# A change to a kernel

A Trainium2 kernel in Tile for eight cores. Each change is traced through the code before it is run; then its result is given, and at the end why.

## The inputs

From the reference program:

~~~python
D_MODEL = 1024
BATCH = 1
SEQ = 1024
DEPTH = 1
CHUNK = 64
HEAD_DIM = 64
RWKV_WIDTH = D_MODEL // 2
ATT_WIDTH = D_MODEL - RWKV_WIDTH
MIX_WIDTH = RWKV_WIDTH + ATT_WIDTH
RWKV_HEADS = RWKV_WIDTH // HEAD_DIM
ATT_HEADS = ATT_WIDTH // HEAD_DIM
KV_HEADS = 2
GROUP = ATT_HEADS // KV_HEADS
KV_WIDTH = KV_HEADS * HEAD_DIM
WINDOW = 128
WINDOW_CHUNKS = WINDOW // CHUNK
DECAY_LORA = 32
ICLR_LORA = 32
VALUE_LORA = 32
GATE_LORA = 96
D_FF = 2816
CONV_WIDTH = 3
N_ATT_COLS = ATT_WIDTH + 2 * KV_WIDTH
N_RWKV_COLS0 = 3 * RWKV_WIDTH + DECAY_LORA + ICLR_LORA + GATE_LORA
N_RWKV_COLS = N_RWKV_COLS0 + VALUE_LORA
N_IN0 = N_ATT_COLS + N_RWKV_COLS0
N_IN = N_ATT_COLS + N_RWKV_COLS
RMS_EPS = 1e-6
LNX_EPS = 64e-5
NEG_INF = -1e30
kernel_name = "hybrid_rwkv7_swa_sink_convffn_adaln"
~~~

The reference program's inputs, by name, type and shape, before any split over the cores:

~~~text
x: bfloat16 [1, 1024, 1024]
c: bfloat16 [1, 1024]
ada_w: bfloat16 [1, 1024, 6144]
ada_b: bfloat16 [1, 6144]
norm_mix_g: bfloat16 [1, 1024]
norm_ffn_g: bfloat16 [1, 1024]
w_in0: bfloat16 [1024, 2464]
w_in: bfloat16 [0, 1024, 2496]
shift_mu0: bfloat16 [1696]
shift_mu: bfloat16 [0, 1728]
rwkv_w0: bfloat16 [1, 512]
rwkv_w_up: bfloat16 [1, 32, 512]
rwkv_a0: bfloat16 [1, 512]
rwkv_a_up: bfloat16 [1, 32, 512]
rwkv_v0: bfloat16 [0, 512]
rwkv_v_up: bfloat16 [0, 32, 512]
rwkv_g_up: bfloat16 [1, 96, 512]
rwkv_k_k: bfloat16 [1, 512]
rwkv_k_a: bfloat16 [1, 512]
rwkv_r_k: bfloat16 [1, 8, 64]
rwkv_lnx_g: bfloat16 [1, 512]
rwkv_lnx_b: bfloat16 [1, 512]
attn_q_gain: bfloat16 [1, 64]
attn_k_gain: bfloat16 [1, 64]
attn_sinks: bfloat16 [1, 8]
w_out: bfloat16 [1, 1024, 1024]
ffn_w_up: bfloat16 [1, 1024, 5632]
ffn_conv_w: bfloat16 [1, 3, 5632]
ffn_conv_b: bfloat16 [1, 5632]
ffn_w_down: bfloat16 [1, 2816, 1024]
~~~

## The kernel

This version passes the check below. Parts that the changes do not touch are left out, as marked.

~~~python
import math
import ml_dtypes
import numpy as np
import concourse.bass as bass
import concourse.tile as tile
from concourse import mybir
from concourse.libnrt import logical_to_physical_core_id
from concourse.replica_groups import PhysicalAddress, get_dma_mask_from_physical
BF = mybir.dt.bfloat16
F32 = mybir.dt.float32
U8 = mybir.dt.uint8
ACT = mybir.ActivationFunctionType
OP = mybir.AluOpType
GROUPS = [list(range(8))]
E05 = math.exp(-0.5)
REF = 32.0 * E05
NEG = -1e30
def input_shard_spec():
    s = ("core_a", "core_b", "hbm")
    return {
        "x": (None, s, None),
        "ada_w": (None, None, s),
# ... lines 23 to 54 left out
def kernel(tc, ins, outs):
    nc = tc.nc
    V, A, G, T, SP = nc.vector, nc.scalar, nc.gpsimd, nc.tensor, nc.sync
# ... lines 58 to 66 left out
    with es:
        keep = es.enter_context(tc.sbuf_pool(name="keep", bufs=1))
        wp = es.enter_context(tc.sbuf_pool(name="wp", bufs=1))
        ps = es.enter_context(tc.psum_pool(name="ps", bufs=4))
        def after(a, b, kind=mybir.DependencyClass.Sync):
            tc.add_manual_dep(a.ins, b.ins.name, mybir.DependencyInfo(kind, mybir.DependencyReason.DATA), reason="order")
        NOSYNC = mybir.DependencyClass.NoSync
        def bank(dt=F32):
            return ps.tile([128, 512 if dt == F32 else 1024], dt, name="b", tag="b")
        def abank(dt=F32):
            return ps.tile([128, 512 if dt == F32 else 1024], dt, name="a", tag="a", bufs=2)
        def cbank(dt=F32):
            return ps.tile([128, 512 if dt == F32 else 1024], dt, name="c", tag="c", bufs=1)
        def gbank(dt=F32):
            return ps.tile([128, 512 if dt == F32 else 1024], dt, name="g", tag="g", bufs=1)
        p1 = tc.sbuf_pool(name="p1", bufs=1)
        p1p = p1.__enter__()
        pe = tc.sbuf_pool(name="pe", bufs=1, side="right")
        pep = pe.__enter__()
        adaw = pep.tile([128, 8, 768], BF, name="adaw")
        wr = pep.tile([128, 8, 3, 64], BF, name="wr")
        xall = pep.tile([128, 4, 8, 256], BF, name="xall")
        xs = pep.tile([128, 1024], BF, name="xs")
        xsT = pep.tile([128, 8, 128], BF, name="xsT")
        junk = pep.tile([128, 1024], BF, name="junk")
        wl = pep.tile([128, 8, 160], BF, name="wl")
        hown = pep.tile([128, 8, 192], BF, name="hown")
        wa = pep.tile([128, 8, 768], BF, name="wa")
        hT = pep.tile([128, 8, 1088], BF, name="hT")
        xo = p1p.tile([128, 1024], BF, name="xo")
        SP.dma_start(out=xo[:], in_=x[0])
        A.preload_act_table_set("natural_log_exp_and_others")
        crow = p1p.tile([16, 128], BF, name="crow")
        A.dma_start(out=crow[0:8, :], in_=ins["c"][0, :].rearrange("(k p) -> k p", p=128))
        A.dma_start(out=crow[8:16, :], in_=ins["norm_mix_g"][0, :].rearrange("(k p) -> k p", p=128))
        adav = ins["ada_w"][0].rearrange("(k p) n -> p k n", p=128)
        cons = keep.tile([128, 576], BF, name="cons")
        A.dma_start(out=cons[:], in_=cst_d[:])
        adab = p1p.tile([6, 128], BF, name="adab")
        A.dma_start(out=adab[:], in_=ins["ada_b"][0, :].rearrange("(j p) -> j p", p=128))
# ... lines 107 to 110 left out
        def load_wr(m):
            return SP.dma_start(out=wr[:, :, m, :], in_=wv[:, :, bass.ds(pid * 64 + (768 + 512 * m), 64)])
        load_wr(1)
        NR = 8
        prow = p1p.tile([NR, 128], BF, name="prow")
        V.memset(prow[:], 0.0)
        def dup(eng, row, ap, prow=prow):
            return eng.dma_start(out=prow[row:row + 1, :].rearrange("o (t c) -> o t c", t=2),
                          in_=ap.unsqueeze(0).unsqueeze(0).to_broadcast([1, 2, 64]))
        mu = ins["shift_mu0"]
        R_W0, R_A0, R_KK, R_MR, R_MK, R_MV, R_ML, R_MG = range(8)
        R_KA, R_RK, R_LG, R_LB, R_QG, R_KG = range(6)
        prow2 = p1p.tile([6, 128], BF, name="prow2")
        G.dma_start(out=prow[R_MR:R_MR + 3, :].rearrange("m (t c) -> m t c", t=2),
                    in_=mu[0:1536].rearrange("(m c) -> m c", m=3)[:, bass.ds(pid * 64, 64)].unsqueeze(1).to_broadcast([3, 2, 64]))
        dup(G, R_ML, mu[1536:1600])
        G.dma_start(out=prow[R_MG:R_MG + 1, 0:96], in_=mu[1600:1696].unsqueeze(0))
# ... lines 128 to 130 left out
        lup = p1p.tile([128, 2, 64], BF, name="lup")
        V.memset(lup[0:64], 0.0)
        G.dma_start(out=lup[0:32, 0, :], in_=ins["rwkv_w_up"][0])
        G.dma_start(out=lup[32:64, 1, :], in_=ins["rwkv_a_up"][0])
        dup(G, R_W0, ins["rwkv_w0"][0, :])
        dup(G, R_A0, ins["rwkv_a0"][0, :])
        dup(G, R_KK, ins["rwkv_k_k"][0, :])
        ident = cons[:, 0:128]
        oblk = cons[:, 128:256]
        cmat = cons[:, 256:384]
        ones = cons[:, 384:512]
        i64 = cons[:, 512:576]
        ident32 = keep.tile([128, 128], F32, name="ident32")
        V.tensor_copy(out=ident32[:], in_=ident)
        refp = keep.tile([128, 5], F32, name="refp")
        for i, val in enumerate((REF, -REF, 64e-5, 1e-6, 1.0)):
            G.memset(refp[:, i:i + 1], val)
        wb = cbank()
        def warm(n, behind=None):
            for i in range(n):
                t = T.matmul(wb[:], ident, cons[:, 0:512], start=True, stop=True)
                if behind is not None and i == 0:
                    after(t, behind, NOSYNC)
            return t
        pb = abank(BF)
        T.transpose(pb[:, 0:16], crow[:], ident[0:16, 0:16])
        cT = keep.tile([128, 16], F32, name="cT")
        V.tensor_copy(out=cT[:], in_=pb[:, 0:16])
        cth = p1p.tile([128, 8], F32, name="cth")
        A.activation(out=cth[:], in_=cT[:, 0:8], func=ACT.Exp, scale=-1.0)
        V.tensor_scalar(out=cth[:], in0=cth[:], scalar1=1.0, scalar2=None, op0=OP.add)
        V.reciprocal(out=cth[:], in_=cth[:])
        csil = p1p.tile([128, 8], BF, name="csil")
        V.tensor_tensor(out=csil[:], in0=cth[:], in1=cT[:, 0:8], op=OP.mult)
        ss = p1p.tile([128, 1], F32, name="ss")
        A.activation(out=junk[:], in_=xo[:], func=ACT.Square, accum_out=ss[:])
        A.activation(out=ss[:], in_=ss[:], func=ACT.Ln, scale=1.0 / 1024, bias=refp[:, 3:4])
        rst_i = A.activation(out=ss[:], in_=ss[:], func=ACT.Exp, scale=-0.5)
        V.tensor_scalar(out=xs[:], in0=xo[:], scalar1=ss[:, 0:1], scalar2=None, op0=OP.mult)
        pt = bank(BF)
        for k in range(8):
            T.transpose(pt[:, 128 * k:128 * k + 128], xs[:, 128 * k:128 * k + 128], ident)
        V.tensor_copy(out=xsT[:], in_=pt[:].rearrange("p (k t) -> p k t", k=8))
        xoT = keep.tile([128, 8, 130], F32, name="xoT")
        pt = bank(BF)
        for k in range(8):
            xol = T.transpose(pt[:, 128 * k:128 * k + 128], xo[:, 128 * k:128 * k + 128], ident)
        A.copy(out=xoT[:, :, 2:130], in_=pt[:].rearrange("p (k t) -> p k t", k=8))
        pa = abank()
        for j in range(6):
            for k in range(8):
                t_ = T.matmul(pa[:, j:j + 1], adaw[:, k, 128 * j:128 * j + 128], csil[:, k:k + 1],
                              start=(k == 0), stop=(k == 7))
                after(t_, xol, NOSYNC)
        m6 = p1p.tile([128, 6], F32, name="m6")
        V.tensor_copy(out=m6[:], in_=pa[:, 0:6])
        pa2 = abank()
        w1_ = warm(7, T.transpose(pa2[0:6, 0:128], m6[:], ident32[:]))
        m6r = keep.tile([6, 128], F32, name="m6r")
        m6i = V.tensor_tensor(out=m6r[:], in0=pa2[0:6, 0:128], in1=adab[:], op=OP.add)
        pp = abank(BF)
        after(T.transpose(pp[:, 0:NR], prow[:], ident[0:NR, 0:NR]), w1_, NOSYNC)
        prm = keep.tile([128, 32], F32, name="prm")
        V.tensor_copy(out=prm[:, 0:NR], in_=pp[:, 0:NR])
        def P(i):
            return prm[:, i:i + 1]
        V.tensor_scalar(out=prm[:, 16:21], in0=prm[:, R_MR:R_MG + 1], scalar1=-1.0, scalar2=1.0, op0=OP.mult, op1=OP.add)
        M1 = {R_MR: 16, R_MK: 17, R_MV: 18, R_ML: 19, R_MG: 20}
        V.tensor_scalar(out=prm[:, 21:23], in0=prm[:, R_W0:R_A0 + 1], scalar1=0.5, scalar2=None, op0=OP.mult)
        HW0, HA0 = P(21), P(22)
        mall = keep.tile([48, 128], F32, name="mall")
        with tc.collective(replica_groups=GROUPS, shared_outs=[mall[:], xall[:]], sems=5) as cc:
            def gather(q):
                return cc.remote_dma_broadcast_einops(xall[:, q], xsT[:, 2 * q:2 * q + 2, :].rearrange("p k t -> p (k t)"),
                                                      remote_sem=cc.sems[q], repeat="R p f -> S p R f")
# ... lines 206 to 215 left out
        mod = keep.tile([128, 48], F32, name="mod")
        modi = V.tensor_copy(out=mod[:], in_=pm[:, 0:48])
        SH1, SC1, G1, SH2, SC2, G2 = [mod[:, 8 * s:8 * s + 8] for s in range(6)]
        gs1 = keep.tile([128, 8], F32, name="gs1")
        V.scalar_tensor_tensor(out=gs1[:], in0=SC1, scalar=1.0, in1=cT[:, 8:16], op0=OP.add, op1=OP.mult)
        G.memset(hT[:, :, 0:64], 0.0)
        htm = []
        for k in range(8):
            o = hT[:, k, 64:1088].rearrange("p (r t) -> p r t", r=8)
            i = xall[:, k // 2, :, 128 * (k % 2):128 * (k % 2) + 128]
            if k in (3, 5):
                A.activation(out=o, in_=i, func=ACT.Identity, scale=gs1[:, k:k + 1], bias=SH1[:, k:k + 1])
            else:
                htm.append(V.tensor_scalar(out=o, in0=i, scalar1=gs1[:, k:k + 1], scalar2=SH1[:, k:k + 1],
                                           op0=OP.mult, op1=OP.add))
        late = [load_wr(0), load_wr(2)]
        msk = p1p.tile([128, 1024], U8, name="msk")
        late.append(SP.dma_start(out=msk[:], in_=msk_d[:]))
        late.append(SP.dma_start(out=wa[:], in_=wv[:, :, 0:768]))
        late.append(SP.dma_start(out=wl[:, :, 64:160], in_=wv[:, :, 2368:2464]))
        gup = p1p.tile([96, 64], BF, name="gup")
        late.append(SP.dma_start(out=gup[:], in_=ins["rwkv_g_up"][0]))
        amk = p1p.tile([128, 192], BF, name="amk")
        late.append(SP.dma_start(out=amk[:], in_=am_d[bass.ds(pid, 1), :, :].rearrange("o p c -> p (o c)")))
        snk = p1p.tile([128, 8], BF, name="snk")
        late.append(SP.dma_start(out=snk[:], in_=ins["attn_sinks"][0, :].partition_broadcast(128)))
        wout = wp.tile([128, 8, 1024], BF, name="wout")
        late.append(SP.dma_start(out=wout[:], in_=ins["w_out"][0].rearrange("(k p) n -> p k n", p=128)))
        flg = keep.tile([128, 1], F32, name="flg")
        late.append(SP.dma_start(out=flg[:], in_=fl_d[bass.ds(pid, 1), :, :].rearrange("o p c -> p (o c)")))
        cw = ins["ffn_conv_w"]
        frow = keep.tile([128, 2, 128], BF, name="frow")
        V.memset(frow[:], 0.0)
        late.append(SP.dma_start(out=frow[0:44, 0, :], in_=ins["ffn_conv_b"][0, :].rearrange("(f p) -> f p", p=128)))
        late.append(SP.dma_start(out=frow[64:108, 0, :], in_=cw[0, 0, :].rearrange("(f p) -> f p", p=128)))
        late.append(SP.dma_start(out=frow[0:44, 1, :], in_=cw[0, 1, :].rearrange("(f p) -> f p", p=128)))
        late.append(SP.dma_start(out=frow[64:108, 1, :], in_=cw[0, 2, :].rearrange("(f p) -> f p", p=128)))
        g2row = keep.tile([8, 128], BF, name="g2row")
        late.append(SP.dma_start(out=g2row[:], in_=ins["norm_ffn_g"][0, :].rearrange("(k p) -> k p", p=128)))
        for d in late:
            after(d, modi)
        tanh_set = A.preload_act_table_set("exp_and_others")
        after(tanh_set, rst_i, NOSYNC)
        after(V.tensor_copy(out=lup[64:128], in_=lup[0:64]), htm[0], NOSYNC)
        def proj(w_of_k, b, ks, behind=None):
            for k in ks:
                for h in range(2):
                    pl_ = T.matmul(b[64 * h:64 * h + 64, :], w_of_k(k), hT[:, k, 64 + 512 * h:576 + 512 * h],
                                   start=(k == 0), stop=(k == 7))
                    if behind:
                        after(pl_, behind, NOSYNC)
            return pl_
        blkr = (bank(), bank(), bank())
        wlkr = (wl[:, :, 0:64], wr[:, :, 1, :], wr[:, :, 0, :])
        for n, ks in ((0, (0, 1)), (1, (0, 1)), (0, (2, 3)), (1, (2, 3)), (0, (4, 5)), (0, (6, 7)), (1, (4, 5, 6, 7)), (2, range(5))):
            prl = proj(lambda k: wlkr[n][:, k, :], blkr[n], ks)
        vbank = cbank()
        last = [None]
        def shift(b, mi, dt=BF):
            st = p1p.tile([128, 514], BF, name=f"st{mi}", tag="st", bufs=2)
            sti = A.activation(out=st[:, 1:513], in_=b[:], func=ACT.Copy, scale=P(mi))
            if mi == R_MV:
                after(sti, pti, NOSYNC)
            V.memset(st[0:64, 0:1], 0.0)
            V.tensor_copy(out=st[64:128, 0:1], in_=st[0:64, 512:513])
            p = p1p.tile([128, 512], dt, name=f"p{mi}")
            if mi == R_MV:
                return b, st, p
            last[0] = V.scalar_tensor_tensor(out=p[:], in0=b[:], scalar=P(M1[mi]), in1=st[:, 0:512], op0=OP.mult, op1=OP.add)
            return p
        pl = shift(blkr[0], R_ML)
        th = p1p.tile([128, 512], BF, name="th")
# ... lines 288 to 290 left out
        def lora(wi, src):
            b = abank()
            for h in (0, 64):
                lol = T.matmul(b[h:h + 64, :], lup[h:h + 64, wi, :], src[h:h + 64, :], start=True, stop=True)
                after(lol, prl, NOSYNC)
            return b, lol
        pw, _ = lora(0, th)
        pal, lol = lora(1, pl)
        prl = proj(lambda k: wr[:, k, 0, :], blkr[2], (5, 6, 7), lol)
        kkr = p1p.tile([128, 512], BF, name="kkr")
        V.tensor_scalar(out=kkr[:], in0=pk[:], scalar1=P(R_KK), scalar2=None, op0=OP.mult)
        ksq = p1p.tile([128, 512], BF, name="ksq")
        G.tensor_tensor(out=ksq[:], in0=kkr[:], in1=kkr[:], op=OP.mult)
        pn = bank()
        pnl = T.matmul(pn[:], oblk, ksq[:], start=True, stop=True)
        after(pnl, prl, NOSYNC)
        pr = shift(blkr[2], R_MR)
        pp2 = abank(BF)
        after(T.transpose(pp2[:, 0:6], prow2[:], ident[0:6, 0:6]), prl, NOSYNC)
        prm2 = keep.tile([128, 16], F32, name="prm2")
        after(V.tensor_copy(out=prm2[:, 0:6], in_=pp2[:, 0:6]), pki, NOSYNC)
        def P2(i):
            return prm2[:, i:i + 1]
        V.tensor_scalar(out=prm2[:, 8:9], in0=P2(R_KA), scalar1=0.5, scalar2=None, op0=OP.mult)
        V.tensor_scalar(out=prm2[:, 9:10], in0=P2(R_KA), scalar1=-0.5, scalar2=1.0, op0=OP.mult, op1=OP.add)
        V.scalar_tensor_tensor(out=prm2[:, 10:11], in0=P2(R_QG), scalar=0.125, in1=P2(R_KG), op0=OP.mult, op1=OP.mult)
        HKA, FKA = P2(8), P2(9)
        pvl_ = proj(lambda k: wr[:, k, 2, :], vbank, range(8), pnl)
        tw = p1p.tile([128, 512], F32, name="tw", tag="f0", bufs=1)
        twi = A.activation(out=tw[:], in_=pw[:], func=ACT.Tanh, scale=0.5, bias=HW0)
        V.tensor_scalar(out=tw[:], in0=tw[:], scalar1=-0.5 * E05, scalar2=-0.5 * E05, op0=OP.mult, op1=OP.add)
        ta = p1p.tile([128, 512], BF, name="ta")
        tai = A.activation(out=ta[:], in_=pal[:], func=ACT.Tanh, scale=0.5, bias=HA0)
        rset = p1p.tile([128, 512], BF, name="rset")
        V.memset(rset[:], 1.0)
        V.memset(rset[:].rearrange("p (c t) -> p c t", c=8)[:, :, 0:1], 0.0)
        cum = p1p.tile([128, 512], F32, name="cum", tag="f1", bufs=1)
        V.tensor_tensor_scan(out=cum[:], data0=rset[:], data1=tw[:], initial=0.0, op0=OP.mult, op1=OP.add)
        Pt = p1p.tile([128, 8, 68], BF, name="Pt")
        G.memset(Pt[:, :, 3:4], math.exp(REF))
        cum8 = cum[:].rearrange("p (c t) -> p c t", c=8)
        Pc = p1p.tile([128, 8], F32, name="Pc")
        iP = p1p.tile([128, 512], BF, name="iP")
        log_set = A.preload_act_table_set("natural_log_exp_and_others")
        rn = p1p.tile([128, 512], F32, name="rn", tag="f2", bufs=1)
        lni = A.activation(out=rn[:], in_=pn[:], func=ACT.Ln)
        A.activation(out=iP[:], in_=cum[:], func=ACT.Exp, scale=-1.0, bias=refp[:, 1:2])
        A.activation(out=rn[:], in_=rn[:], func=ACT.Exp, scale=-1.0)
        A.activation(out=Pt[:, :, 4:68], in_=cum8, func=ACT.Exp, bias=refp[:, 0:1])
        pti = A.activation(out=Pc[:], in_=cum8[:, :, 63], func=ACT.Exp)
        for t in (thi, twi, tai):
            after(log_set, t, NOSYNC)
        after(lni, log_set, NOSYNC)
        pvb, pvs, pv = shift(vbank, R_MV)
        AR = p1p.tile([128, 2, 512], BF, name="AR")
        s8 = lambda t: t[:].rearrange("p (c t) -> p c t", c=8)
        nega = p1p.tile([128, 512], BF, name="nega")
        V.tensor_scalar(out=nega[:], in0=ta[:], scalar1=-0.5, scalar2=-0.5, op0=OP.mult, op1=OP.add)
        bt = p1p.tile([128, 512], BF, name="bt")
        V.tensor_tensor(out=nega[:], in0=nega[:], in1=kkr[:], op=OP.mult)
        V.tensor_tensor(out=nega[:], in0=nega[:], in1=iP[:], op=OP.mult)
        V.tensor_tensor(out=AR[:, 0, :].rearrange("p (c t) -> p c t", c=8), in0=s8(kkr), in1=Pt[:, :, 3:67], op=OP.mult)
        V.scalar_tensor_tensor(out=bt[:], in0=rn[:], scalar=1e24, in1=nega[:], op0=OP.min, op1=OP.mult)
        V.tensor_tensor(out=AR[:, 1, :].rearrange("p (c t) -> p c t", c=8), in0=s8(pr), in1=Pt[:, :, 4:68], op=OP.mult)
        k2 = p1p.tile([128, 512], BF, name="k2")
        ta2 = p1p.tile([128, 512], BF, name="ta2")
        G.tensor_scalar(out=ta2[:], in0=ta[:], scalar1=HKA, scalar2=FKA, op0=OP.mult, op1=OP.add)
        G.tensor_tensor(out=k2[:], in0=pk[:], in1=ta2[:], op=OP.mult)
        kt = p1p.tile([128, 512], BF, name="kt")
        kti = G.tensor_tensor(out=kt[:], in0=k2[:], in1=iP[:], op=OP.mult)
        rk = p1p.tile([128, 512], BF, name="rk")
        after(G.tensor_tensor(out=rk[:], in0=pr[:], in1=k2[:], op=OP.mult), kti, NOSYNC)
        G.tensor_scalar(out=rk[:], in0=rk[:], scalar1=P2(R_RK), scalar2=None, op0=OP.mult)
        V.tensor_copy(out=hown[:], in_=hT[:, :, bass.ds(pid * 128, 192)])
        bq = abank()
        for a in range(4):
            for k in range(8):
                ql_ = T.matmul(bq[:, 128 * a:128 * a + 128], wa[:, k, 128 * a:128 * a + 128],
                               hown[:, k, 64:192], start=(k == 0), stop=(k == 7))
                after(ql_, pvl_, NOSYNC)
        Q = [slice(0, 64), slice(64, 128)]
        GB = p1p.tile([128, 8, 2, 64], BF, name="GB")
        GK = p1p.tile([128, 8, 2, 64], BF, name="GK")
        M0 = p1p.tile([128, 8, 64], BF, name="M0")
        for t in (GB, GK, M0):
            V.memset(t[:], 0.0)
        mk1 = msk[:, 0:512].rearrange("p (c t) -> p c t", c=4)
        mk2 = msk[:, 512:1024].rearrange("p (c t) -> p c t", c=8)
# ... lines 379 to 382 left out
        mk14 = msk[:, 0:512].rearrange("p (c a t) -> p c a t", c=4, a=2)
        bm = [bank(), bank()]
        bs = [bank(), bank()]
        for h in range(2):
            for _, cl, e in hsubs(h):
                T.matmul(bm[h][Q[e], 64 * cl:64 * cl + 64], AR[Q[h], 0, tsl(cl, e)], bt[Q[h], tsl(cl, e)], start=True, stop=True)
            for _, cl, e in hsubs(h):
                matl = T.matmul(bs[h][Q[e], 128 * cl:128 * cl + 128], bt[Q[h], tsl(cl, e)], AR[Q[h], :, tsl(cl, e)],
                         start=True, stop=True)
            V.copy_predicated(out=M0[:, 4 * h:4 * h + 4, :], mask=mk2[:, 0:4, :],
                              data=bm[h][:, 0:256].rearrange("p (c t) -> p c t", c=4))
            gbi = V.copy_predicated(out=GB[:, 4 * h:4 * h + 4, 0, :], mask=mk14[:, :, 0, :],
                              data=bs[h][:].rearrange("p (c a t) -> p c a t", c=4, a=2)[:, :, 0, :])
        bkv = abank()
        for k in range(8):
            kvl_ = T.matmul(bkv[:, 0:192], wa[:, k, 512:640], hown[:, k, :], start=(k == 0), stop=(k == 7))
            after(kvl_, matl, NOSYNC)
        MR = p1p.tile([128, 8, 3, 64], BF, name="MR", tag="MR", bufs=2)
        pin = lambda a, b: (after(a, b, NOSYNC), a)[1]
        inv0 = V.tensor_tensor(out=MR[:, :, 2, :], in0=GB[:, :, 0, :], in1=i64.unsqueeze(1).to_broadcast([128, 8, 64]), op=OP.add)
        sql = []
        def square(h, m, mt, dst, both=True):
            b = bank()
            for _, cl, e in hsubs(h):
                c = 4 * h + cl
                q_ = T.matmul(b[Q[e], 128 * cl:128 * cl + 64], mt(Q[e], c), m(Q[e], c), start=True, stop=True)
                if both:
                    T.matmul(b[Q[e], 128 * cl + 64:128 * cl + 128], m(Q[e], c), mt(Q[e], c), start=True, stop=True)
            ev = A.copy if h == 0 else V.tensor_copy
            n_ = 2 if both else 1
            sql.append(q_)
            return ev(out=dst[:, 4 * h:4 * h + 4, 0:n_, :], in_=b[:].rearrange("p (c a t) -> p c a t", c=4, a=2)[:, :, 0:n_, :])
        mev = [square(h, lambda q, c: M0[q, c, :], lambda q, c: GB[q, c, 0, :], MR) for h in range(2)]
        pin(inv0, mev[1])
        after(V.scalar_tensor_tensor(out=pv[:], in0=pvb[:], scalar=P(M1[R_MV]), in1=pvs[:, 0:512], op0=OP.mult, op1=OP.add), gbi, NOSYNC)
        def incl(vb):
            for h in range(2):
                pin(V.copy_predicated(out=GB[:, 4 * h:4 * h + 4, 1, :], mask=mk14[:, :, 1, :],
                                  data=bs[h][:].rearrange("p (c a t) -> p c a t", c=4, a=2)[:, :, 1, :]), vb)
        TM = p1p.tile([128, 8, 3, 64], BF, name="TM")
        X = p1p.tile([128, 8, 128], BF, name="X")
        def time_major(h, pb_, ab):
            b = cbank(BF)
            for cl in range(4):
                t1 = slice(128 * cl, 128 * cl + 128)
                for n, src in enumerate((AR[Q[h], 0, t1], bt[Q[h], t1], kt[Q[h], t1], pv[Q[h], t1])):
                    o = 256 * cl + 64 * n
                    pin(T.transpose(b[:, o:o + 64], src, ident[Q[h], Q[h]]), pb_)
            src = b[:].rearrange("p (c n t) -> p c n t", c=4, n=4)
            pin(A.copy(out=X[:, 4 * h:4 * h + 4, 0:64], in_=src[:, :, 0, :]), ab)
            pin(A.copy(out=TM[:, 4 * h:4 * h + 4, :, :], in_=src[:, :, 1:4, :]), ab)
        qT = p1p.tile([128, 4, 128], BF, name="qT")
        A.copy(out=qT[:], in_=bq[:].rearrange("p (a t) -> p a t", a=4))
        asq = p1p.tile([128, 704], BF, name="asq")
        A.activation(out=asq[:, 0:512], in_=bq[:], func=ACT.Square)
        A.activation(out=asq[:, 512:704], in_=bkv[:, 0:192], func=ACT.Square)
        bgo = gbank()
        for k in range(8):
            bgl_ = T.matmul(bgo[0:96, 0:129], wl[:, k, 64:160], hown[:, k, 63:192], start=(k == 0), stop=(k == 7))
            after(bgl_, sql[1], NOSYNC)
        gst = p1p.tile([96, 128], BF, name="gst")
        A.activation(out=gst[:], in_=bgo[0:96, 0:128], func=ACT.Copy, scale=prm[0:96, R_MG:R_MG + 1])
        gl = p1p.tile([96, 128], F32, name="gl")
        V.scalar_tensor_tensor(out=gl[:], in0=bgo[0:96, 1:129], scalar=prm[0:96, 20:21], in1=gst[:], op0=OP.mult, op1=OP.add)
        after(A.activation(out=gl[:], in_=gl[:], func=ACT.Exp, scale=-1.0), lni, NOSYNC)
        A.activation(out=gl[:], in_=gl[:], func=ACT.Ln, bias=refp[0:96, 4:5])
        gso = p1p.tile([96, 128], BF, name="gso")
        A.activation(out=gso[:], in_=gl[:], func=ACT.Exp, scale=-1.0)
        gall = p1p.tile([96, 8, 128], BF, name="gall")
        with tc.collective(replica_groups=GROUPS, shared_outs=[gall[:]], sems=1) as cc:
            n_ = cc.remote_dma_broadcast_einops(gall[:], gso[:], remote_sem=cc.sems[0], repeat="R p f -> S p R f")
            cc.wait_inc(cc.sems[0], n_, acquire=[gall[:]])
        va = p1p.tile([96, 128], BF, name="va")
        vb = p1p.tile([96, 128], BF, name="vb")
        an = p1p.tile([128, 200], F32, name="an")
        def values(pb_, ab):
            for j, t_ in enumerate((va, vb)):
                for k in range(8):
                    pin(T.matmul(bkv[0:96, 192 + 128 * j:320 + 128 * j], hown[:, k, 96 * j:96 * j + 96], wa[:, k, 640:768],
                                 start=(k == 0), stop=(k == 7)), pb_)
            pin(A.copy(out=va[:], in_=bkv[0:96, 192:320]), ab)
            pin(A.copy(out=vb[:], in_=bkv[0:96, 320:448]), ab)
        def norms(pb_, ab):
            ban = abank()
            for a in range(4):
                pin(T.matmul(ban[:, 2 * a:2 * a + 2], asq[:, 128 * a:128 * a + 128], oblk[:, ::64], start=True, stop=True), pb_)
            pin(T.matmul(ban[:, 8:200], oblk, asq[:, 512:704], start=True, stop=True), pb_)
            pin(A.activation(out=an[:], in_=ban[:, 0:200], func=ACT.Ln, scale=1.0 / 64, bias=refp[:, 3:4]), ab)
            A.activation(out=an[:], in_=an[:], func=ACT.Exp, scale=-0.5)
        def akv(pb_, ab):
            b = cbank()
            for h, cl, e in subs:
                c = 4 * h + cl
                pin(T.matmul(b[Q[e], 64 * c:64 * c + 64], GK[Q[e], c, 0, :], TM[Q[e], c, 2, :], start=True, stop=True), pb_)
            pin(A.copy(out=X[:, :, 64:128], in_=b[:].rearrange("p (c t) -> p c t", c=8)), ab)
        def mat1(dst, src, h, pb_, vb):
            b = cbank()
            for _, cl, e in hsubs(h):
                pin(T.matmul(b[Q[e], 128 * cl:128 * cl + 128], src[Q[h], tsl(cl, e)], AR[Q[h], :, tsl(cl, e)],
                             start=True, stop=True), pb_)
            pin(V.copy_predicated(out=dst[:, 4 * h:4 * h + 4, :, :].rearrange("p c a t -> p c (a t)"), mask=mk1,
                                  data=b[:].rearrange("p (c t) -> p c t", c=4)), vb)
        nsnk = p1p.tile([128, 8], F32, name="nsnk")
        pin(V.tensor_scalar(out=nsnk[:], in0=snk[:], scalar1=-1.0, scalar2=None, op0=OP.mult), inv0)
        mx = p1p.tile([128, 8], F32, name="mx")
        nmx = p1p.tile([128, 8], F32, name="nmx")
        den = p1p.tile([128, 8], F32, name="den")
        es_ = p1p.tile([128, 8], F32, name="es_")
        prb = p1p.tile([128, 8, 192], BF, name="prb")
        def score_mm(a, b_, pb_, get=None):
            s = slice(64 * b_, 64 * b_ + 64)
            b = (get or abank)()
            pin(T.matmul(b[:, 0:384].rearrange("p (i t) -> p i t", i=2), ident, amk[:].unsqueeze(1).to_broadcast([128, 2, 192]),
                         start=True, stop=False), pb_)
            for i in range(2):
                sl_ = T.matmul(b[:, 192 * i:192 * i + 192], qT[s, 2 * a + i, :], kT[s, a, :], start=False, stop=(i == 1))
            return b, sl_
        def scores(a, b_, b, vb):
            hs = slice(4 * a + b_, 4 * a + 4, 2)
            pin(V.tensor_reduce(out=mx[:, hs], in_=b[:, 0:384].rearrange("p (i t) -> p i t", i=2), axis=mybir.AxisListType.X, op=OP.max), vb)
            V.scalar_tensor_tensor(out=nmx[:, hs], in0=mx[:, hs], scalar=-1.0, in1=an[:, hs], op0=OP.mult, op1=OP.mult)
            V.tensor_tensor(out=nmx[:, hs], in0=nmx[:, hs], in1=nsnk[:, hs], op=OP.min)
            for i in range(2):
                g = 4 * a + 2 * i + b_
                A.activation(out=prb[:, g, :], in_=b[:, 192 * i:192 * i + 192], func=ACT.Exp, bias=nmx[:, g:g + 1],
                             scale=an[:, g:g + 1], accum_out=den[:, g:g + 1])
        def normalise(a, vb):
            h4 = slice(4 * a, 4 * a + 4)
            pin(V.tensor_tensor(out=es_[:, h4], in0=nmx[:, h4], in1=nsnk[:, h4], op=OP.subtract), vb)
            A.activation(out=es_[:, h4], in_=es_[:, h4], func=ACT.Exp)
            pin(V.tensor_tensor(out=den[:, h4], in0=den[:, h4], in1=es_[:, h4], op=OP.add), vb)
            V.reciprocal(out=den[:, h4], in_=den[:, h4])
            for g in range(4 * a, 4 * a + 4):
                n_ = V.tensor_scalar(out=prb[:, g, :], in0=prb[:, g, :], scalar1=den[:, g:g + 1], scalar2=None, op0=OP.mult)
            return n_
        kT = p1p.tile([128, 2, 192], BF, name="kT")
        def keys(b_, vb):
                pin(V.scalar_tensor_tensor(out=kT[Q[b_], b_, :], in0=bkv[Q[b_], 0:192], scalar=prm2[Q[b_], 10:11], in1=an[Q[b_], 8:200],
                                           op0=OP.mult, op1=OP.mult), vb)
                pin(V.tensor_copy(out=kT[Q[1 - b_], b_, :], in_=kT[Q[b_], b_, :]), vb)
        sb = []
        for n in range(1, 6):
            Mn = p1p.tile([128, 8, 3, 64], BF, name="MR", tag="MR", bufs=2)
            if n < 5:
                nev = [square(h, lambda q, c: MR[q, c, 0, :], lambda q, c: MR[q, c, 1, :], Mn, n < 4) for h in range(2)]
            bt_ = [gbank(), bank()]
            tev = []
            for h in range(2):
# ... lines 531 to 539 left out
                else:
                    tev.append(V.tensor_tensor(out=Mn[:, 4:8, 2, :], in0=src, in1=MR[:, 4:8, 2, :], op=OP.add))
            if n == 1:
                incl(mev[1])
# ... lines 544 to 558 left out
        Xc = p1p.tile([128, 8, 128], BF, name="Xc")
        for h in range(2):
            b = bank()
            for _, cl, e in hsubs(h):
                c = 4 * h + cl
# ... lines 564 to 569 left out
        GT = p1p.tile([128, 8, 64], BF, name="GT")
        HZ = p1p.tile([128, 8, 2, 64], F32, name="HZ")
        V.memset(HZ[:, :, 0, :], 0.0)
        bs = [bank(), bank()]
        bh = [bank(), bank()]
        v4 = lambda b, lo: b[:, lo:lo + 256].rearrange("p (c t) -> p c t", c=4)
        for e in range(2):
            for h in range(2):
                T.matmul(bs[e][Q[h], 0:256].rearrange("p (c t) -> p c t", c=4), i64[Q[e], :],
                         i64[Q[e], :].unsqueeze(1).to_broadcast([64, 4, 64]), start=True, stop=False)
                for cl in range(4):
                    T.matmul(bs[e][Q[h], 64 * cl:64 * cl + 64], Xc[Q[e], 4 * h + cl, 0:64], TM[Q[e], 4 * h + cl, 0, :],
                             start=False, stop=(cl == 3))
            A.copy(out=GT[:, e::2, :], in_=v4(bs[e], 0))
        for e in range(2):
# ... lines 585 to 589 left out
            V.tensor_tensor(out=HZ[:, e::2, 1, :], in0=v4(bh[e], 0),
                            in1=Pc[:, e::2].unsqueeze(2).to_broadcast([128, 4, 64]), op=OP.mult)
        Z = p1p.tile([128, 8, 2, 64], BF, name="Z")
        for i in (0, 4):
            V.tensor_copy(out=Z[:, i, 0, :], in_=i64)
            V.memset(Z[:, i, 1, :], 0.0)
        ZE = p1p.tile([128, 2, 2, 64], BF, name="ZE")
        ET = p1p.tile([128, 64], BF, name="ET")
        SS = p1p.tile([128, 2, 64], BF, name="SS")
        QT = p1p.tile([128, 8, 64], BF, name="QT")
        y1 = p1p.tile([128, 512], F32, name="y1", tag="f0", bufs=1)
        W = p1p.tile([128, 512], BF, name="W")
        def step(i):
            b = bank()
            p = slice(0, 64) if i == 7 else slice(0, 128)
            for h in range(1 if i == 7 else 2):
                m_ = T.matmul(b[Q[h], 0:128], GT[Q[h], i, :], Z[Q[h], i, :, :], start=True, stop=True)
            v_ = V.scalar_tensor_tensor(out=ZE[p, i // 4, :, :] if i % 4 == 3 else Z[p, i + 1, :, :],
                                   in0=b[p, 0:128].rearrange("p (a t) -> p a t", a=2),
                                   scalar=Pc[p, i:i + 1], in1=HZ[p, i, :, :], op0=OP.mult, op1=OP.add)
            return m_, v_
        def qt(e):
            b = (cbank, bank)[e]()
            for h in range(2):
                for cl in range(4):
                    T.matmul(b[Q[h], 64 * cl:64 * cl + 64], Xc[Q[e], 4 * h + cl, 0:64], GB[Q[e], 4 * h + cl, 1, :],
                             start=True, stop=True)
            V.tensor_tensor(out=QT[:, e::2, :], in0=v4(b, 0),
                            in1=AR[:, 1, :].rearrange("p (c t) -> p c t", c=8)[:, e::2, :], op=OP.add)
            for h in range(2):
                for cl in range(4):
# ... lines 621 to 624 left out
        for j in range(4):
            step(j)
            m_, v_ = step(4 + j)
            if j == 0:
                bb = cbank()
                pin(T.matmul(bb[:], oblk, rk[:], start=True, stop=True), m_)
                bon = p1p.tile([128, 512], BF, name="bon")
                pin(A.copy(out=bon[:], in_=bb[:]), v_)
                G.tensor_tensor(out=bon[:], in0=bon[:], in1=pv[:], op=OP.mult)
                G.tensor_scalar(out=bon[:], in0=bon[:], scalar1=P2(R_LB), scalar2=None, op0=OP.add)
            if j == 1:
                sb.append(score_mm(1, 0, m_, gbank)[0])
# ... lines 637 to 645 left out
        for h, i in [(h, i) for i in range(8) for h in range(2) if 8 * h + i > 3]:
            bwl = T.matmul(bw[Q[h], 64 * i:64 * i + 64], Z[Q[h], i, 0, :], QT[Q[h], i, :], start=True, stop=True)
        b = bank(BF)
        T.transpose(b[Q[1], 0:64], ZE[Q[1], 0, 0, :], ident[Q[1], Q[1]])
        T.transpose(b[Q[0], 0:64], ZE[Q[0], 1, 0, :], ident[Q[0], Q[0]])
        V.tensor_copy(out=ET[:], in_=b[:, 0:64])
        b = bank()
        T.matmul(b[Q[0], 0:64], ET[Q[0], :], ZE[Q[0], 0, 1, :], start=True, stop=True)
        V.tensor_tensor(out=SS[Q[1], 0, :], in0=b[Q[0], 0:64], in1=ZE[Q[0], 1, 1, :], op=OP.add)
        A.copy(out=W[:, 256:512], in_=bw[:, 256:512])
        wl_ = A.copy(out=W[Q[1], 0:256], in_=bw[Q[1], 0:256])
        T.matmul(b[Q[1], 0:64], ET[Q[1], :], SS[Q[1], 0, :], start=True, stop=True)
        ssl = V.tensor_tensor(out=SS[Q[1], 1, :], in0=b[Q[1], 0:64], in1=ZE[Q[1], 0, 1, :], op=OP.add)
        scores(1, 1, sb[3], v_)
        prl_ = normalise(1, ssl)
        by = bank()
        yb = p1p.tile([128, 512], BF, name="yb")
        ysq = p1p.tile([128, 512], BF, name="ysq")
        rv = p1p.tile([128, 512], F32, name="rv", tag="f1", bufs=1)
        rvb = p1p.tile([128, 512], BF, name="rvb")
        HC = (slice(0, 256), slice(256, 512))
# ... lines 667 to 678 left out
        sg = p1p.tile([128, 512], BF, name="sg")
        pin(A.copy(out=sg[:], in_=bg[:]), wl_)
        G.tensor_tensor(out=bon[:], in0=bon[:], in1=sg[:], op=OP.mult)
        bcs, bvs = [bank(), bank()], [gbank(), bank()]
        for c in range(2):
            ybl = V.tensor_tensor(out=yb[:, HC[c]], in0=by[:, HC[c]], in1=y1[:, HC[c]], op=OP.add)
        bcls = []
        for c in range(2):
            bcl = T.matmul(bcs[c][:, 0:256], cmat, yb[:, HC[c]], start=True, stop=True)
            bcls.append(bcl)
            A.activation(out=ysq[:, HC[c]], in_=bcs[c][:, 0:256], func=ACT.Square, scale=0.125)
        for c in range(2):
            gnl = T.matmul(bvs[c][:, 0:256], oblk, ysq[:, HC[c]], start=True, stop=True)
            A.activation(out=rv[:, HC[c]], in_=bvs[c][:, 0:256], func=ACT.Ln, bias=refp[:, 2:3])
            A.activation(out=rvb[:, HC[c]], in_=rv[:, HC[c]], func=ACT.Exp, scale=-0.5)
        pab = p1p.tile([96, 2, 2, 4, 128], BF, name="pab")
# ... lines 695 to 710 left out
        oH = keep.tile([128, 12, 2], BF, name="oH")
        V.tensor_copy(out=oH[:, 0:4, :], in_=bo[:].rearrange("p (a t) -> p a t", a=4)[:, :, 126:128])
        oT = keep.tile([128, 4, 130], BF, name="oT")
        A.copy(out=oT[:, :, 2:130], in_=bo[:].rearrange("p (a t) -> p a t", a=4))
        z = p1p.tile([128, 512], BF, name="z")
        ysend = keep.tile([64, 8, 130], BF, name="ysend")
# ... lines 717 to 725 left out
        V.tensor_copy(out=ysend[:, 1:8, 0:2], in_=ysend[:, 0:7, 128:130])
        pe.__exit__(None, None, None)
        w1 = es.enter_context(tc.sbuf_pool(name="w1", bufs=1, side="right", reuse_waits="tile"))
        NFT = 22
        NU1, ND1 = 8, 4
# ... lines 731 to 733 left out
        def load_up(pool, behind=None):
            q = len(wup)
            t = pool.tile([128, 8, 2, 256], BF, name=f"wup{q}")
            for g in range(2):
                d = SP.dma_start(out=t[:, :, g, :], in_=wuv[:, :, g, 256 * q:256 * q + 256])
                if behind:
                    after(d, behind)
            wup.append(t)
        def load_dn(pool, behind=None):
            q = len(wdn)
            t = pool.tile([128, 2, 1024], BF, name=f"wdn{q}")
            d = SP.dma_start(out=t[:], in_=wdv[:, 2 * q:2 * q + 2, :])
            if behind:
                after(d, behind)
            wdn.append(t)
        for q in range(NU1 - 1):
            load_up(w1)
        G.tensor_copy(out=oH[:, 4:12, :], in_=xoT[:, :, 128:130])
        oall = keep.tile([128, 8, 24], BF, name="oall")
# ... lines 753 to 758 left out
        G.tensor_copy(out=oT[:, :, 0:2], in_=prev_[:, 0:4, :])
        G.tensor_copy(out=xoT[:, :, 0:2], in_=prev_[:, 4:12, :])
# ... lines 761 to 764 left out
        fpm = keep.tile([128, 264], F32, name="fpm")
        pin(V.tensor_copy(out=fpm[:], in_=pt[:, 0:264]), ysl)
        CB = lambda f: fpm[:, f:f + 1]
        CW = lambda j, f: fpm[:, (64, 128, 192)[j] + f:(64, 128, 192)[j] + f + 1]
        gs2 = keep.tile([128, 8], F32, name="gs2")
        V.scalar_tensor_tensor(out=gs2[:], in0=SC2, scalar=1.0, in1=fpm[:, 256:264], op0=OP.add, op1=OP.mult)
        yall = keep.tile([64, 8, 130], BF, name="yall")
# ... lines 772 to 783 left out
        yT = keep.tile([128, 4, 130], BF, name="yT")
        yv = yall[:].rearrange("p (a b) f -> p b a f", b=2)
        yti = V.tensor_copy(out=yT[0:64], in_=yv[:, 0])
        V.tensor_copy(out=yT[64:128], in_=yv[:, 1])
        p1.__exit__(None, None, None)
        w2 = es.enter_context(tc.sbuf_pool(name="w2", bufs=1, reuse_waits="tile"))
        for what in "dddduddudduddud":
            if what == "u":
                load_up(w1 if len(wup) < NU1 else w2, yti)
            else:
                load_dn(w1 if len(wdn) < ND1 else w2, yti)
        p2 = es.enter_context(tc.sbuf_pool(name="p2", bufs=1, reuse_waits="tile"))
        xm = p2.tile([128, 8, 130], F32, name="xm")
        bms = abank()
        xqs = []
        for m in range(8):
# ... lines 800 to 806 left out
            xq = p2.tile([128, 130], BF, name=f"xq{m}")
# ... lines 808 to 813 left out
        rs = p2.tile([128, 130], F32, name="rs")
        A.activation(out=rs[:], in_=bms[:, 0:130], func=ACT.Ln, scale=1.0 / 1024, bias=refp[:, 3:4])
        rse = A.activation(out=rs[:], in_=rs[:], func=ACT.Exp, scale=-0.5)
        after(A.preload_act_table_set("silu_and_others"), rse, NOSYNC)
        h2 = p2.tile([128, 8, 130], BF, name="h2")
        sh2f = keep.tile([128, 8], F32, name="sh2f")
        after(V.tensor_scalar(out=sh2f[:], in0=SH2, scalar1=flg[:, 0:1], scalar2=None, op0=OP.mult), yti, NOSYNC)
        xn2 = p2.tile([128, 8, 130], F32, name="xn2")
# ... lines 822 to 829 left out
        gT = p2.tile([128, NFT, 128], BF, name="gT")
        ring = [0]
        def ubank():
            ring[0] += 1
            return (bank, abank, bank, bank, abank, bank, gbank)[ring[0] % 7]()
        def up_mm(b, f, g, k):
            T.matmul(b[:, 0:130], wup[f // 2][:, k, g, 128 * (f % 2):128 * (f % 2) + 128], h2[:, k, :], start=(k == 0), stop=(k == 7))
        def up_act(bs, f):
            acc = []
            for g in range(2):
                b = bs[g]
                fi = 22 * g + f
                t = p2.tile([128, 128], F32, name=f"t{g}", tag=f"t{g}", bufs=3)
# ... lines 843 to 846 left out
            sl = p2.tile([128, 128], F32, name="sl", tag="sl", bufs=3)
            A.activation(out=sl[:], in_=acc[0][:], func=ACT.Silu)
            (V if f >= NFT - 2 else G).tensor_tensor(out=gT[:, f, :], in0=sl[:], in1=acc[1][:], op=OP.mult)
        def down_mm(o, m, f, t=slice(0, 128), first=True, last=True):
            return T.matmul(o, wdn[f // 2][:, f % 2, 128 * m:128 * m + 128], gT[:, f, t], start=(f == 0 and first), stop=(f == NFT - 1 and last))
        FIRST, LAG = 2, 5
# ... lines 853 to 876 left out
        xf = p2.tile([128, 8, 128], BF, name="xf")
        pieces = []
        PIECES = ((0, 2, 0, 128), (2, 4, 0, 128), (4, 6, 0, 128), (6, 8, 0, 64), (6, 8, 64, 128))
        for lo_, hi, r0, r1 in PIECES:
# ... lines 881 to 895 left out
            piece = p2.tile([r1 - r0, n_], BF, name=f"piece{lo_}_{r0}")
            A.copy(out=piece[:], in_=pt[0:r1 - r0, 0:n_])
            pieces.append(piece)
        whole = {lo_: p2.tile([128, 8, 128 * (hi - lo_)], BF, name=f"got{lo_}") for lo_, hi, r0, r1 in PIECES if r0 == 0}
# ... lines 900 to 913 left out
~~~

## The check

Each version is built for the chip and then run in the instruction-level simulator with its race detector on. The run must end, and the outputs must be finite and agree with the reference within bounds. A version can fail by a data race, a semaphore race, a deadlock, NaN or inf, wrong values, a read of memory that it has not written, or a refusal by the build. The simulator fills memory that was never written with NaN and refuses most reads of bytes that still belong to an earlier tile. Tile gives a tile its slot at its first write; tiles of one tag take their slots in the order in which the code first writes them, while other ready work may be reordered; a deadlock over slots is found when the kernel is built.

## Change 1, to the kernel above

~~~diff
--- before.py
+++ after.py
@@ -257,6 +257,9 @@
         tanh_set = A.preload_act_table_set("exp_and_others")
         after(tanh_set, rst_i, NOSYNC)
         after(V.tensor_copy(out=lup[64:128], in_=lup[0:64]), htm[0], NOSYNC)
+        rset = p1p.tile([128, 512], BF, name="rset")
+        G.memset(rset[:], 1.0)
+        G.memset(rset[:].rearrange("p (c t) -> p c t", c=8)[:, :, 0:1], 0.0)
         def proj(w_of_k, b, ks, behind=None):
             for k in ks:
                 for h in range(2):
@@ -302,8 +305,9 @@
         ksq = p1p.tile([128, 512], BF, name="ksq")
         G.tensor_tensor(out=ksq[:], in0=kkr[:], in1=kkr[:], op=OP.mult)
         pn = bank()
-        pnl = T.matmul(pn[:], oblk, ksq[:], start=True, stop=True)
-        after(pnl, prl, NOSYNC)
+        for i in range(4):
+            pnl = T.matmul(pn[:, 2 * i:2 * i + 2], ksq[:, 128 * i:128 * i + 128], oblk[:, ::64], start=True, stop=True)
+            after(pnl, prl, NOSYNC)
         pr = shift(blkr[2], R_MR)
         pp2 = abank(BF)
         after(T.transpose(pp2[:, 0:6], prow2[:], ident[0:6, 0:6]), prl, NOSYNC)
@@ -321,36 +325,38 @@
         V.tensor_scalar(out=tw[:], in0=tw[:], scalar1=-0.5 * E05, scalar2=-0.5 * E05, op0=OP.mult, op1=OP.add)
         ta = p1p.tile([128, 512], BF, name="ta")
         tai = A.activation(out=ta[:], in_=pal[:], func=ACT.Tanh, scale=0.5, bias=HA0)
-        rset = p1p.tile([128, 512], BF, name="rset")
-        V.memset(rset[:], 1.0)
-        V.memset(rset[:].rearrange("p (c t) -> p c t", c=8)[:, :, 0:1], 0.0)
+        nega = p1p.tile([128, 512], BF, name="nega")
+        A.activation(out=nega[:], in_=ta[:], func=ACT.Copy, scale=-0.5, bias=-0.5)
+        G.tensor_tensor(out=nega[:], in0=nega[:], in1=kkr[:], op=OP.mult)
         cum = p1p.tile([128, 512], F32, name="cum", tag="f1", bufs=1)
-        V.tensor_tensor_scan(out=cum[:], data0=rset[:], data1=tw[:], initial=0.0, op0=OP.mult, op1=OP.add)
+        cumi = V.tensor_tensor_scan(out=cum[:], data0=rset[:], data1=tw[:], initial=0.0, op0=OP.mult, op1=OP.add)
+        rn = p1p.tile([128, 8], F32, name="rn")
+        rnb = p1p.tile([128, 8], BF, name="rnb")
+        after(V.reciprocal(out=rn[:], in_=pn[:, 0:8]), cumi, NOSYNC)
+        V.tensor_scalar(out=rnb[:], in0=rn[:], scalar1=1e24, scalar2=None, op0=OP.min)
+        rnp = bank()
+        for i in range(4):
+            for h in range(2):
+                T.matmul(rnp[64 * h:64 * h + 64, 128 * i:128 * i + 128], rnb[:, 2 * i + h:2 * i + h + 1].to_broadcast([128, 64]), ident, start=True, stop=True)
         Pt = p1p.tile([128, 8, 68], BF, name="Pt")
         G.memset(Pt[:, :, 3:4], math.exp(REF))
         cum8 = cum[:].rearrange("p (c t) -> p c t", c=8)
         Pc = p1p.tile([128, 8], F32, name="Pc")
         iP = p1p.tile([128, 512], BF, name="iP")
-        log_set = A.preload_act_table_set("natural_log_exp_and_others")
-        rn = p1p.tile([128, 512], F32, name="rn", tag="f2", bufs=1)
-        lni = A.activation(out=rn[:], in_=pn[:], func=ACT.Ln)
-        A.activation(out=iP[:], in_=cum[:], func=ACT.Exp, scale=-1.0, bias=refp[:, 1:2])
-        A.activation(out=rn[:], in_=rn[:], func=ACT.Exp, scale=-1.0)
+        iPi = A.activation(out=iP[:], in_=cum[:], func=ACT.Exp, scale=-1.0, bias=refp[:, 1:2])
         A.activation(out=Pt[:, :, 4:68], in_=cum8, func=ACT.Exp, bias=refp[:, 0:1])
         pti = A.activation(out=Pc[:], in_=cum8[:, :, 63], func=ACT.Exp)
         for t in (thi, twi, tai):
-            after(log_set, t, NOSYNC)
-        after(lni, log_set, NOSYNC)
+            after(iPi, t, NOSYNC)
+        log_set = A.preload_act_table_set("natural_log_exp_and_others")
+        after(log_set, pti, NOSYNC)
         pvb, pvs, pv = shift(vbank, R_MV)
         AR = p1p.tile([128, 2, 512], BF, name="AR")
         s8 = lambda t: t[:].rearrange("p (c t) -> p c t", c=8)
-        nega = p1p.tile([128, 512], BF, name="nega")
-        V.tensor_scalar(out=nega[:], in0=ta[:], scalar1=-0.5, scalar2=-0.5, op0=OP.mult, op1=OP.add)
         bt = p1p.tile([128, 512], BF, name="bt")
-        V.tensor_tensor(out=nega[:], in0=nega[:], in1=kkr[:], op=OP.mult)
         V.tensor_tensor(out=nega[:], in0=nega[:], in1=iP[:], op=OP.mult)
         V.tensor_tensor(out=AR[:, 0, :].rearrange("p (c t) -> p c t", c=8), in0=s8(kkr), in1=Pt[:, :, 3:67], op=OP.mult)
-        V.scalar_tensor_tensor(out=bt[:], in0=rn[:], scalar=1e24, in1=nega[:], op0=OP.min, op1=OP.mult)
+        V.tensor_tensor(out=bt[:], in0=rnp[:], in1=nega[:], op=OP.mult)
         V.tensor_tensor(out=AR[:, 1, :].rearrange("p (c t) -> p c t", c=8), in0=s8(pr), in1=Pt[:, :, 4:68], op=OP.mult)
         k2 = p1p.tile([128, 512], BF, name="k2")
         ta2 = p1p.tile([128, 512], BF, name="ta2")
@@ -363,7 +369,7 @@
         G.tensor_scalar(out=rk[:], in0=rk[:], scalar1=P2(R_RK), scalar2=None, op0=OP.mult)
         V.tensor_copy(out=hown[:], in_=hT[:, :, bass.ds(pid * 128, 192)])
         bq = abank()
-        for a in range(4):
+        for a in range(2):
             for k in range(8):
                 ql_ = T.matmul(bq[:, 128 * a:128 * a + 128], wa[:, k, 128 * a:128 * a + 128],
                                hown[:, k, 64:192], start=(k == 0), stop=(k == 7))
@@ -393,10 +399,12 @@
                               data=bm[h][:, 0:256].rearrange("p (c t) -> p c t", c=4))
             gbi = V.copy_predicated(out=GB[:, 4 * h:4 * h + 4, 0, :], mask=mk14[:, :, 0, :],
                               data=bs[h][:].rearrange("p (c a t) -> p c a t", c=4, a=2)[:, :, 0, :])
+        for a in range(2, 4):
+            for k in range(8):
+                ql_ = T.matmul(bq[:, 128 * a:128 * a + 128], wa[:, k, 128 * a:128 * a + 128],
+                               hown[:, k, 64:192], start=(k == 0), stop=(k == 7))
+                after(ql_, matl, NOSYNC)
         bkv = abank()
-        for k in range(8):
-            kvl_ = T.matmul(bkv[:, 0:192], wa[:, k, 512:640], hown[:, k, :], start=(k == 0), stop=(k == 7))
-            after(kvl_, matl, NOSYNC)
         MR = p1p.tile([128, 8, 3, 64], BF, name="MR", tag="MR", bufs=2)
         pin = lambda a, b: (after(a, b, NOSYNC), a)[1]
         inv0 = V.tensor_tensor(out=MR[:, :, 2, :], in0=GB[:, :, 0, :], in1=i64.unsqueeze(1).to_broadcast([128, 8, 64]), op=OP.add)
@@ -436,15 +444,18 @@
         asq = p1p.tile([128, 704], BF, name="asq")
         A.activation(out=asq[:, 0:512], in_=bq[:], func=ACT.Square)
         A.activation(out=asq[:, 512:704], in_=bkv[:, 0:192], func=ACT.Square)
+        for k in range(8):
+            kvl_ = T.matmul(bkv[:, 0:192], wa[:, k, 512:640], hown[:, k, :], start=(k == 0), stop=(k == 7))
+            after(kvl_, sql[1], NOSYNC)
         bgo = gbank()
         for k in range(8):
             bgl_ = T.matmul(bgo[0:96, 0:129], wl[:, k, 64:160], hown[:, k, 63:192], start=(k == 0), stop=(k == 7))
-            after(bgl_, sql[1], NOSYNC)
+            after(bgl_, kvl_, NOSYNC)
         gst = p1p.tile([96, 128], BF, name="gst")
         A.activation(out=gst[:], in_=bgo[0:96, 0:128], func=ACT.Copy, scale=prm[0:96, R_MG:R_MG + 1])
         gl = p1p.tile([96, 128], F32, name="gl")
         V.scalar_tensor_tensor(out=gl[:], in0=bgo[0:96, 1:129], scalar=prm[0:96, 20:21], in1=gst[:], op0=OP.mult, op1=OP.add)
-        after(A.activation(out=gl[:], in_=gl[:], func=ACT.Exp, scale=-1.0), lni, NOSYNC)
+        after(A.activation(out=gl[:], in_=gl[:], func=ACT.Exp, scale=-1.0), log_set, NOSYNC)
         A.activation(out=gl[:], in_=gl[:], func=ACT.Ln, bias=refp[0:96, 4:5])
         gso = p1p.tile([96, 128], BF, name="gso")
         A.activation(out=gso[:], in_=gl[:], func=ACT.Exp, scale=-1.0)
~~~

### Trace

1. The hunks in order.
- Hunk 1: `rset` (p1p, BF, [128, 512]) is created earlier and filled by two GpSimd memsets.
- Hunk 2: `pn` (tag "b") gets four matmuls of two columns, with `ksq` stationary and `oblk[:, ::64]` moving.
- Hunk 3: the `rset` memsets leave V. `nega` moves up to ACT and G. `rn` shrinks to [128, 8], `rnb` is new, and `rnp = bank()` takes eight matmuls. `lni` and the Ln/Exp pair on `rn` go. `log_set` moves behind `pti`. `bt` reads `rnp`.
- Hunk 4: the first `bq` loop covers a = 0, 1.
- Hunk 5: a = 2, 3 of `bq` come after `matl`, and the `bkv[:, 0:192]` matmuls leave this place. `bkv = abank()` stays.
- Hunk 6: those `bkv` matmuls reappear after the two Squares into `asq`. `bgl_` is ordered behind `kvl_`, and the `gl` Exp behind `log_set`.

2. `rset`: does a reader see it unfilled? The memsets write all 512 columns with 1.0, then columns 0, 64, ..., 448 with 0.0. The only printed reader is the scan `data0=rset[:]`, later in the code, so it depends on both writes. GpSimd writes SBUF here, not PSUM. The two memsets overlap only within one core's own partitions, and Tile tracks that write after write as well. This closes on `G.memset(rset[:], 1.0)` standing before the scan.

3. `pn`: are shapes and values consistent? For i = 0 the stationary operand is `ksq[:, 0:128]` ([128 rows, 128 tokens]) and the moving operand is columns 0 and 64 of `oblk`, so the output is [128 tokens, 2] at `pn[:, 0:2]`. For i = 3 it is `pn[:, 6:8]`. Columns 0 to 7 are all written, and `pn[:, 0:8]` is all that is read. `norms` uses the same operand form, with `oblk` as a block of ones per 64 rows (its definition in _consts is left out; `norms` relies on the same reading). Each matmul has start and stop in one instruction, so clearing `has_written` over the bank loses nothing: the Trainium skill's PSUM page says that only bits are cleared, not data.

4. `rnp`: does it hold the per-token factor? The stationary operand is `rnb[:, 2i+h]` broadcast to 64 columns and the moving operand is `ident`. The output is [64, 128], with entry (m, n) = sum over t of rnb[t] * I[t, n] = rnb[n]. First trip i = 0, h = 0: rows 0 to 63, columns 0 to 127. Middle trip i = 2, h = 0: rows 0 to 63, columns 256 to 383. Last trip i = 3, h = 1: rows 64 to 127, columns 384 to 511. Every element is written. `bt` then multiplies one PSUM and one SBUF operand on V, within the one-PSUM-input limit. The old form was exp(-ln(n)) = 1/n capped at 1e24; the new one is `reciprocal` with `min` 1e24, rounded to bf16. The products with the zeros of `ident` stay finite because the cap is applied first.

5. Slots of tag "b" (four): `blkr` takes three, `pn` takes the fourth, and `rnp` reuses the first of these that comes free. `blkr[0]` and `blkr[1]` are read by earlier shifts. Then come `bm` (two) and `bs` (two). Does a `bs` matmul wait on `rnp` in a circle? `rnp` is released after `bt`, and the `bs` and `bm` matmuls need `bt` in any case. `pn` is released by the reciprocal, which waits only on `pnl` and follows `cumi` on V. No cycle.

6. ACT order: `nega` is `ACT.Copy` with immediate scale and bias, giving -0.5*ta - 0.5, the same as the V form. The G multiply by `kkr` stays in SBUF, and the later V multiply by `iP` follows it. `iPi` is held behind `thi`, `twi`, `tai`, all earlier in the code (`thi` is made in left-out lines 288 to 290). Exp lies in `exp_and_others` as well as in the log set, so the Exps before `log_set` are served. The later Ln uses follow it, the first of them through the `gl` Exp being put behind `log_set`. The printed uses of `lni` are all replaced.

7. `bq`: columns 0 to 255 come early and 256 to 511 after `matl`. The readers `qT` and the first Square stand after both loops in the code, so both wait for them. A `first_mm` in a later group clears bits of finished groups only. This holds.

8. `bkv`: who writes its bytes before the first reader? In the old code the loop with `T.matmul(bkv[:, 0:192], wa[:, k, 512:640], ...)` stood directly under `bkv = abank()`. That loop is now gone. Between the call and the Squares, the printed text holds `MR`, `inv0`, `square` and its two calls, the `pv` update, the definitions of `incl` and `time_major`, and `qT`. No line range is left out there, and none of these names `bkv`. `values` writes columns 192 to 447, is only defined later, and does not cover 0:192.

9. The reader: `A.activation(out=asq[:, 512:704], in_=bkv[:, 0:192], func=ACT.Square)`. The diff leaves it in place as context, and the eight `kvl_` matmuls now follow it. Could dependency tracking still bring the matmuls first? Dependencies come from access history in code order. When the Square is recorded, `bkv` has no write, so no read-after-write edge to `kvl_` arises. What arises is the reverse: the first matmul overwrites what the Square reads, so it must wait for the Square. The added `after(kvl_, sql[1], NOSYNC)` concerns TensorE alone and orders nothing with ACT.

10. What does the Square find? Tag "a" has two slots, used in turn by `pw`, `pal`, `pp2`, `bq` and `bkv`. Since a tile gets its slot at its first write, `bkv` owns none when the Square is recorded. If the bytes of the slot meant for it are read anyway, they are those of an earlier tile such as `pp2`, or never written under this tile. Either way the read comes before any write of the tile. Even if the read were let through, `asq[:, 512:704]` would feed the key norms through `ban[:, 8:200]` and `an`, so the values would be wrong.

11. The rest of the hunk: `bgl_` behind `kvl_` is the same queue, forwards in the code. `sql[1]` exists, since both `square` calls of `mev` have run. `keys` and `values` follow the new place of the matmuls. Nothing further turns up.

12. Weighing: steps 2 to 7 leave sound arithmetic and ordering. Steps 8 to 10 leave one fault that holds on every schedule, the Square of `bkv[:, 0:192]` ahead of its only writer. A complaint by the builder about a tile with no slot is conceivable, but its nature is still a read before the write. The forecast is a refused read of unwritten or foreign bytes, met before any comparison of values.

Verdict before the run: it reads memory that it has not written, or goes out of bounds (chance of passing: 3 in 100).

### Result

The version read memory that it had not written, or went out of bounds.

~~~text
concourse.bass_interp.WorkerFailure: Worker process crashed during simulation: 1 (exit code 1), 2 (exit code 1), 3 (exit code 1), 4 (exit code 1), 5 (exit code 1), 6 (exit code 1), 7 (exit code 1), 8 (exit code 1)
Worker 1 raised RuntimeError: Attempt to read data for psum tensor a_575 (id: 23) accessed memory that's potentially conflicting with
- a_397 (line 77, id: 14)
(The other workers' errors are in this exception's `raised`, and on stderr.)
~~~

## Trying a fix

Steps 8 and 9 found this. `a_575` (id 23) is `bkv`; `a_397` (line 77, id 14) is an earlier tag "a" tile, by the printed `bank` calls likely `pal` rather than step 10's `pp2`. The Square must follow the moved matmuls, which preserves their later placement.

~~~diff
--- before.py
+++ after.py
@@ -444,8 +444,8 @@
         asq = p1p.tile([128, 704], BF, name="asq")
         A.activation(out=asq[:, 0:512], in_=bq[:], func=ACT.Square)
-        A.activation(out=asq[:, 512:704], in_=bkv[:, 0:192], func=ACT.Square)
         for k in range(8):
             kvl_ = T.matmul(bkv[:, 0:192], wa[:, k, 512:640], hown[:, k, :], start=(k == 0), stop=(k == 7))
             after(kvl_, sql[1], NOSYNC)
+        A.activation(out=asq[:, 512:704], in_=bkv[:, 0:192], func=ACT.Square)
         bgo = gbank()
         for k in range(8):
~~~

All eight matmuls now write `bkv[:, 0:192]` before the Square in code order, so its read waits for them. `sql[1]` depends on neither this Square nor `bkv`, so no cycle appears, and no slot or byte is added. The remaining risk is a hidden fault of change 1: the bf16 rounding of `rnb` and `nega` against the bounds, or something in the left-out lines. Neither looks large. Chance of passing: 88 in 100.

The patched version passed the check.

The run confirms that moving the Square below the `kvl_` loop removes the refused read, and that the values hold; the patched version was not run on a chip. The patch cures the fault and gives up nothing of the change: the `kvl_` matmuls keep their late place. `nega` was a `BF` tile before the change as well, so of the two roundings named above only that of `rnb` was new. Naming `pal` as the earlier tile stays a guess: the count of tiles spans left-out lines, and the run does not test it.

## Why change 1 failed

The deciding rule is stated with the check: a tile gets its slot at its first write, and the simulator refuses most reads of bytes that still belong to an earlier tile. Before the change the `kvl_` loop stood directly under `bkv = abank()`, so the Square followed its writers.

A chip would be harmed too (not run): by the code, `asq[:, 512:704]` would hold squares of stale data, and `norms` feeds them to `an` and `keys`.

The trace in hindsight. Steps 8 to 10 decided it: the printed lines between `bkv = abank()` and the Square contain no write of `bkv`, and the later matmuls cannot supply one. Step 10 left open whether the bytes were an earlier tile's or never written; the message settles it as an earlier tile's, while which variable that tile is stays open. Step 6 rested on left-out lines for `thi`, and step 3 on the left-out definition of `oblk`. The patched version passed with every other edit of the change kept, which supports steps 2 to 7 in the simulator only.

To carry over. When a change moves the writes that fill a tile further down, check every reader between their old place and the new one. A reader left above does not wait for them, and it meets bytes that they have not yet written; if nothing else has written the tile before, the tile has no slot either.
